# A change to a kernel

A Trainium2 kernel in Tile. Each change is traced through the code before it is run; then its result is given, and at the end why.

## The inputs

From the reference program:

~~~python
D_MODEL = 1024
BATCH = 1
SEQ = 256
DEPTH = 2
GRID_W = 64
CTX_LEN = 256
NORM_EPS = 1e-6
FFN_DIM = 4 * D_MODEL
HEAD_DIM = 64
RWKV_DIM = D_MODEL // 2
RWKV_HEADS = RWKV_DIM // HEAD_DIM
DECAY_LORA = 64
AAA_LORA = 64
GATE_LORA = 128
RWKV_COLS = 3 * RWKV_DIM + DECAY_LORA + AAA_LORA + GATE_LORA
RWKV_GN_EPS = 64e-5
DIFF_V = 2 * HEAD_DIM
DIFF_HEADS = (D_MODEL // 2) // DIFF_V
DIFF_QK = DIFF_HEADS * 2 * HEAD_DIM
DIFF_COLS = 2 * DIFF_QK + DIFF_HEADS * DIFF_V
HYB_IN = RWKV_COLS + DIFF_COLS
MIX_WIDTH = RWKV_DIM + DIFF_HEADS * DIFF_V
Q_BLOCK = 128
ROPE_BASE = 10000.0
ROPE_AXIS = HEAD_DIM // 2
D_INNER = 2 * D_MODEL
SSD_HEAD_DIM = 64
SSD_HEADS = D_INNER // SSD_HEAD_DIM
SSD_GROUPS = 8
SSD_HPG = SSD_HEADS // SSD_GROUPS
D_STATE = 128
CONV_W = 5
CONV_DIM = D_INNER + 2 * SSD_GROUPS * D_STATE
SSD_IN = D_INNER + CONV_DIM + SSD_HEADS
CHUNK = 128
N_EVEN = (DEPTH + 1) // 2
N_ODD = DEPTH // 2
kernel_name = "hybrid_rwkv7_diffattn_ssd_dit"
~~~

The reference program's inputs, by name, type and shape:

~~~text
x: float32 [1, 256, 1024]
c: float32 [1, 1024]
ctx: float32 [1, 256, 1024]
c_ctx: float32 [1024]
ada_w: float32 [2, 1024, 6144]
ada_b: float32 [2, 6144]
norm1_g: float32 [2, 1024]
norm2_g: float32 [2, 1024]
mlp_w1: float32 [2, 1024, 4096]
mlp_w2: float32 [2, 4096, 1024]
hy_w_in: float32 [1, 1024, 3328]
hy_w_out: float32 [1, 1024, 1024]
rwkv_mu: float32 [1, 1792]
rwkv_w0: float32 [1, 2, 512]
rwkv_w_up: float32 [1, 2, 64, 512]
rwkv_a0: float32 [1, 2, 512]
rwkv_a_up: float32 [1, 2, 64, 512]
rwkv_g_up: float32 [1, 128, 512]
rwkv_k_k: float32 [1, 512]
rwkv_k_a: float32 [1, 512]
rwkv_r_k: float32 [1, 8, 64]
rwkv_ln_w: float32 [1, 512]
rwkv_ln_b: float32 [1, 512]
diff_lq1: float32 [1, 64]
diff_lk1: float32 [1, 64]
diff_lq2: float32 [1, 64]
diff_lk2: float32 [1, 64]
diff_subln_g: float32 [1, 128]
ssd_w_in: float32 [1, 1024, 6176]
ssd_conv_w: float32 [1, 5, 4096]
ssd_conv_b: float32 [1, 4096]
ssd_dt_bias: float32 [1, 2, 32]
ssd_a_log: float32 [1, 2, 32]
ssd_d: float32 [1, 32]
ssd_norm_g: float32 [1, 2048]
ssd_w_out: float32 [1, 2048, 1024]
norm_f_g: float32 [1024]
~~~

## The kernel

This version passes the check below. Parts that the changes do not touch are left out, as marked.

~~~python
from contextlib import ExitStack
from itertools import chain, islice
import concourse.bass as bass
import concourse.tile as tile
from concourse import mybir
F32 = mybir.dt.float32
F32R = mybir.dt.float32r
I32 = mybir.dt.int32
AF = mybir.ActivationFunctionType
ALU = mybir.AluOpType
AX = mybir.AxisListType
PSUM = bass.MemoryType.PSUM
DRAM = bass.MemoryType.DRAM
ADD, SUB, MUL, MIN, MAX = ALU.add, ALU.subtract, ALU.mult, ALU.min, ALU.max
D = 1024
T = 256
NT = 512
EPS = 1e-6
GN_EPS = 64e-5
LAM0 = 0.8 - 0.6
NEG_E = -0.6065306597126334
PK = {}
# ... lines 23 to 30 left out
NPK = _o
def _cols(spec):
    d, o = {}, 0
    for n, w in spec:
        d[n] = (o, w)
        o += w
    return d, o
CT, NCT = _cols((("id", 128), ("ones", 128), ("bones", 128), ("mf", 128), ("mb", 128), ("cm", 256)))
CA, NCA = _cols((("perm", 128), ("cos", 256), ("sin", 256)))
CS, NCS = _cols((("trif", 128), ("trib", 128), ("strf", 128), ("strb", 128)))
def build(ctx: ExitStack, tc, xT, cT, pk_d, ct_d, ca_d, cs_d, lora_d, gup_d, cb_d, ada_w, adaT, w_in, w_out, w1, w2,
# ... lines 42 to 44 left out
    def dump(name, ap):
        if dbg is not None and name in dbg:
            nc.sync.dma_start(out=dbg[name], in_=ap)
    const = ctx.enter_context(tc.tile_pool(name="const", bufs=1))
    main = ctx.enter_context(tc.tile_pool(name="main", bufs=1))
    gen = ctx.enter_context(tc.tile_pool(name="gen", bufs=2))
    cm = ExitStack()
    mid = cm.enter_context(tc.tile_pool(name="mid", bufs=1, side="right"))
    dram = ctx.enter_context(tc.tile_pool(name="dram", bufs=1, space=DRAM))
    def ps_pools(stack, *bufs, names=("mm", "g", "ch")):
        for n, b in zip(names, bufs):
            PS[n] = stack.enter_context(tc.tile_pool(name=f"ps_{n}", bufs=b, space=PSUM, reuse_waits="tile"))
    PS = {}
    def mm(o, l, r, start=True, stop=True):
        pe.matmul(o, lhsT=l, rhs=r, start=start, stop=stop)
    def tt(o, a, b, op):
        dve.tensor_tensor(o, a, b, op)
    def ts(o, a, s1, op0, s2=None, op1=None):
        if op1 is None:
            dve.tensor_scalar(o, a, s1, None, op0)
        else:
            dve.tensor_scalar(o, a, s1, s2, op0, op1)
    def stt(o, a, s, b, op0, op1):
        dve.scalar_tensor_tensor(o, a, s, b, op0, op1)
    def actf(o, i, f, scale=1.0, bias=0.0, **kw):
        act.activation(out=o, in_=i, func=f, scale=scale, bias=bias, **kw)
    def psm(shape, name="mm"):
        return PS["mm"].tile(shape, F32, name=name, tag="mm")
    def psg(shape, name="g"):
        return PS["g"].tile(shape, F32, name=name, tag="g")
    def psc(shape, name="ch"):
        return PS["ch"].tile(shape, F32, name=name, tag="ch")
    pk = const.tile([128, NPK], F32, name="pk")
    nc.sync.dma_start(out=pk, in_=pk_d)
    ct = const.tile([128, 256], F32, name="ct")
    nc.sync.dma_start(out=ct, in_=ct_d[:, 0:256])
    def PV(n):
        o, w = PK[n]
        return pk[:, o:o + w]
    ident, ones = ct[:, 0:128], ct[:, 128:256]
    def rsqrt(x, scale, eps, n, tag):
        y, xh, t = (gen.tile([128, n], F32, name="nw_" + k, tag=tag + k) for k in "yxt")
# ... lines 87 to 89 left out
        for _ in range(3):
# ... lines 91 to 100 left out
    def w_raw_tile(shape):
        return wpool.tile(shape, F32, name="wraw", tag="raw", bufs=3)
    def w_raw(view, shape, q=nc.sync):
        r = w_raw_tile(shape)
        q.dma_start(out=r, in_=view)
        return r
    def w_split(raw, shape, eng=dve, cp=False):
        h = wpool.tile(shape, F32R, name="wh", tag="wh", bufs=3)
        l = wpool.tile(shape, F32R, name="wl", tag="wl", bufs=3)
        if cp:
            pool.tensor_copy(h, raw)
        else:
            actf(h, raw, AF.Copy)
        eng.tensor_tensor(l, raw, h.bitcast(F32), SUB)
        return h, l
    def kview(w):
        return w.rearrange("(p j) n -> p j n", j=8)
    def fview(w):
        return w.rearrange("(j p) n -> p j n", p=128)
    def w_tiles(view, c0, n, eng=dve, npool=0, ncp=0):
        for b in range(0, n, 128):
            w = min(128, n - b)
            yield w_split(w_raw(view[:, :, c0 + b:c0 + b + w], [128, 8, w]), [128, 8, w],
                          pool if b < 128 * npool else eng, b < 128 * ncp)
    def gemm(ps, wt, rh, rl, n0, n1, k0=0, start=True, stop=True):
        h, l = wt
        for k in range(8):
            st, sp = start and k == 0, stop and k == 7
            mm(ps, h[:, k], rh[:, k0 + k, n0:n1], st, False)
            mm(ps, h[:, k], rl[:, k0 + k, n0:n1], False, False)
            mm(ps, l[:, k], rh[:, k0 + k, n0:n1], False, sp)
    csil = const.tile([128, 8, 32], F32, name="csil")
    cth = const.tile([128, 16], F32, name="cth")
# ... lines 134 to 137 left out
    mods = [const.tile([128, 6, 2, 8], F32, name=f"mods{l}") for l in range(2)]
    def ada(jobs, alloc, w, ahead=3, q=None):
        tiles = [(l, m, j, c) for l, m in jobs for j in range(8) for c in range(0, D, w)]
        raws = []
        n = w // 8
        def load():
            if tiles:
                l, m, j, c = tiles.pop(0)
                r = alloc([128, w], "araw")
                (nc.sync if q is None else q).dma_start(
                    out=r, in_=ada_w.rearrange("(p j) n -> p j n", j=8)[:, j, m * D + c:m * D + c + w])
                raws.append(r)
        for _ in range(ahead):
            load()
        for l, m in jobs:
            bank = psc([128, 512], "adaps")
            ps, pm = bank[:, 0:256].rearrange("p (a f) -> p a f", a=2), bank[:, 256:272].rearrange("p (j s) -> p j s", s=2)
            for j in range(8):
                for c in range(0, 128, n):
                    r = raws.pop(0).rearrange("p (f j) -> p j f", j=8)
                    for g in range(4):
                        mm(ps[32 * g:32 * g + 32, :, c:c + n], csil[:, j], r[:, g::4], j == 0 and c == 0, j == 7 and c + n == 128)
                    load()
                yield
            row = gen.tile([128, 2, 128], F32, name="adarow", tag="adarow", bufs=1)
            actf(row, ps, AF.Copy)
            for a in range(2):
                mm(pm[:, 4 * a:4 * a + 4], row[:, a], ident.rearrange("p (g e) -> p g e", e=32)[:, :, 0:2])
            o = PK["adab"][0] + l * 48 + m * 8
            bias = pk[:, o:o + 8].unsqueeze(1).to_broadcast([128, 2, 8])
            tt(mods[l][:, m], pm.rearrange("p j s -> p s j"), bias, ADD)
            yield
    def ada_rows(jobs, p, bufs, ahead, q, W):
        cb = p.tile([128, 2, D], F32, name="cb")
# ... lines 172 to 182 left out
        def load():
            if tiles:
                m, j, c = tiles.pop(0)
                raws.append(p.tile([128, W], F32, name="arow", tag="arow", bufs=bufs))
                q.dma_start(out=raws[-1], in_=adaT[m][:, j, c:c + W])
        for _ in range(ahead):
            load()
        yield
        for l, m, ns in jobs:
            sums = gen.tile([128, 2, 8, n], F32, name="asum", tag="asum", bufs=1)
# ... lines 193 to 204 left out
            tt(o, sums[:, 0:ns, :, 0], pk[:, b:b + 8].unsqueeze(1).to_broadcast([128, ns, 8]), ADD)
    def run(*gs):
        while True:
            for g, n in gs:
                for _ in range(n):
                    if next(g, g) is g and g is gs[0][0]:
                        return
    def norm_acc(p, n):
        return [p.tile([128, T], F32, name=f"acc{n}"), None, 0]
    def norm_add(acc, x):
        a, _, n = acc
        acc[2] += 1
        if n == 0:
            actf(a, x, AF.Square)
        else:
            sq = gen.tile([128, T], F32, name="sq", tag="sq" if n < 7 else "nap", bufs=2)
            actf(sq, x, AF.Square)
            if n < 7:
                tt(a, a, sq, ADD)
            else:
                acc[1] = sq
    def norm_rstd(acc):
        ps = psg([128, 2], "nps")
        for i, a in enumerate(acc[0:2]):
            for q in range(2):
                mm(ps[:, q:q + 1], a[:, q * 128:q * 128 + 128], ones[:, 0:1], i == 0 and q == 0, i == 1 and q == 1)
        r = rsqrt(ps, 1.0 / D, EPS, 2, "nr")
        pb = psg([128, T], "npb")
        for q in range(2):
            mm(pb[:, q * 128:q * 128 + 128], r[:, q:q + 1].to_broadcast([128, 128]), ident)
        return pb
    def norm(x, accs, l, gname, m_sh, m_sc, hh, hl, ss, eng=dve):
        g = PV(gname)[:, l * 8:l * 8 + 8]
        pbs, gs = {}, {}
        for s in ss:
            pbs[s] = norm_rstd(accs[s])
            gs[s] = gen.tile([128, 8], F32, name="gs", tag="gs", bufs=2)
            stt(gs[s], mods[l][:, m_sc, s], 1.0, g, ADD, MUL)
        for j in range(8):
            yield
            for s in ss:
                c = slice(s * T, s * T + T)
                t = gen.tile([128, T], F32, name="nap", tag="nap", bufs=2)
                stt(t, x[s][:, j], gs[s][:, j:j + 1], pbs[s], MUL, MUL)
                sh = mods[l][:, m_sh, s, j:j + 1]
                actf(hh[:, j, c], t, AF.Identity, bias=sh)
                eng.scalar_tensor_tensor(hl[:, j, c], t, sh, hh[:, j, c].bitcast(F32), ADD, SUB)
    def halloc():
        hh = main.tile([128, 8, NT], F32R, name="hh", tag="hh")
        hl = main.tile([128, 8, NT], F32R, name="hl", tag="hl")
        return hh, hl
    def residual(ps, x, l, m, j, accs=None, dst=None, ss=None):
        dst = dst or x
        for i, s in enumerate(ss or range(len(x))):
            stt(dst[s][:, j], ps[:, i * T:i * T + T], mods[l][:, m, s, j:j + 1], x[s][:, j], MUL, ADD)
            if accs is not None:
                norm_add(accs[s], dst[s][:, j])
    E2 = [slice(0, 64), slice(64, 128)]
    Q = lambda d, b: slice(64 * d + 32 * b, 64 * d + 32 * b + 32)
    with ExitStack() as c1:
# ... lines 265 to 267 left out
        reg = c1.enter_context(tc.tile_pool(name="reg", bufs=1))
        cr = reg.tile([128, NCT - 256], F32, name="cr")
        def CV(n):
            o, w = CT[n]
            return cr[:, o - 256:o - 256 + w]
        def r4(shape, name):
            return reg.tile(shape, F32, name=name, tag="r4", bufs=6)
        wv = kview(w_in)
        todo, ready = [], []
        def w_unit():
            w_ahead(3)
            return ready.pop(0)
        def w_ahead(n):
            while todo and len(ready) < n:
                v, c, k, eng = todo.pop(0)
                r, h, l = (reg.tile([128, 4, 128], dt, name=nm, tag=nm, bufs=b)
                           for nm, dt, b in (("rw", F32, 3), ("rh", F32R, 3), ("rl", F32R, 3)))
                nc.sync.dma_start(out=r, in_=v[:, k:k + 4, c:c + 128])
                actf(h, r, AF.Copy)
                eng.tensor_tensor(l, r, h.bitcast(F32), SUB)
                ready.append((h, l))
        def unit(ps, ah, al, k0, start, stop, c=slice(0, NT), wt=None):
            h, l = wt or w_unit()
            for k in range(4):
                mm(ps, h[:, k], ah[:, k0 + k, c], start and k == 0, False)
                mm(ps, h[:, k], al[:, k0 + k, c], False, False)
                mm(ps, l[:, k], ah[:, k0 + k, c], False, stop and k == 3)
        def in_half(ps, i):
            unit(ps, hh, hl, 4 * i, i == 0, i == 1)
        def enqueue(v, cols, ks=(0, 4), engs=(pool,)):
            todo.extend((v, c, k, engs[i % len(engs)]) for i, c in enumerate(cols) for k in ks)
        for k in (0, 4):
            enqueue(wv, [1536, 512], (k,), (dve,))
        enqueue(wv, [0, 1024], (0, 4), (dve,))
        for hp in range(1, 4):
            enqueue(wv, [512 + 128 * hp, 128 * hp, 1024 + 128 * hp], (0, 4), (dve,))
        enqueue(wv, [1664], (0, 4), (dve,))
        for hd in range(4):
            enqueue(wv, [1792 + 512 * i + 128 * hd for i in range(3)])
        def split(src, hi, lo):
            actf(hi, src, AF.Copy)
            tt(lo, src, hi.bitcast(F32), SUB)
        with tc.tile_pool(name="x0", bufs=1) as xp:
            x0 = [xp.tile([128, 8, T], F32, name=f"x0{s}") for s in range(2)]
            nc.sync.dma_start(out=x0[0], in_=xT)
            nc.sync.dma_start(out=x0[1], in_=cT)
            i = iter(range(16))
            araw = lambda sh, n: r4(sh, n) if next(i) % 3 else xp.tile(sh, F32, name=n, tag="araw", bufs=3)
            run((ada([(0, 0), (0, 1)], araw, D), 1))
            w_ahead(3)
            hh, hl = halloc()
            gs = {}
            for s in range(2):
                acc = norm_acc(xp, s)
                for j in range(8):
                    norm_add(acc, x0[s][:, j])
                pb = norm_rstd(acc)
                for j in range(8):
                    tt(x0[s][:, j], x0[s][:, j], pb, MUL)
                gs[s] = gen.tile([128, 8], F32, name="gs", tag="gs", bufs=2)
                stt(gs[s], mods[0][:, 1, s], 1.0, PV("n1")[:, 0:8], ADD, MUL)
            for j in range(8):
                for s in range(2):
                    c = slice(s * T, s * T + T)
                    t = gen.tile([128, T], F32, name="nap", tag="nap", bufs=2)
                    m_ = gs[s][:, j:j + 1], mods[0][:, 0, s, j:j + 1]
                    actf(hh[:, j, c], x0[s][:, j], AF.Identity, scale=m_[0], bias=m_[1])
                    ts(t, x0[s][:, j], m_[0], MUL, m_[1], ADD)
                    tt(hl[:, j, c], t, hh[:, j, c].bitcast(F32), SUB)
        dump("mods0", mods[0][:, 0:2])
        dump("hh", hh.bitcast(F32))
        dump("hl", hl.bitcast(F32))
        mixd = dram.tile([128, 8, NT], F32, name="mixd")
        bond = [dram.tile([128, 4, T], F32, name=f"bond{i}") for i in range(2)]
        gated = dram.tile([128, 4, NT], F32, name="gated")
        vtd = dram.tile([NT, 512], F32, name="vtd")
        ard = dram.tile([128, 2, 4, 512], F32, name="ard")
        bkd = dram.tile([128, 4, 1024], F32, name="bkd")
        scr = [[dram.tile([128, 1024], F32, name=f"{n}scr{i}") for n in "LZY"] for i in range(2)]
        def ar_tile(p, name):
            return p.tile([128, 2, 4, 4, 2, 64], F32, name="AR", tag=name)
        def bk_tile(p, name):
            return p.tile([128, 4, 4, 4, 64], F32, name="BK", tag=name)
        R1, R0 = dict(AR=ar_tile(mid, "ar"), BK=bk_tile(mid, "bk")), {}
        for i, R in enumerate((R0, R1)):
            R["PC"] = reg.tile([128, 2, 4, 4], F32, name=f"PC{i}")
            R["TT"] = reg.tile([128, 4, 8, 64], F32, name=f"TT{i}")
        def rwkv_T(R, s, eng):
            L_, Z_, Y_ = scr[s]
            TT = R["TT"]
# ... lines 358 to 365 left out
            Z = r4([128, 32, 32], "Z")
# ... lines 367 to 370 left out
            for q in range(31):
                n, m = 31 - q, q + 1
                tb = reg.tile([128, 256], F32, name="tb", tag="tb", bufs=1)
# ... lines 374 to 382 left out
            ZX = r4([128, 4, 8, 32], "ZX")
# ... lines 384 to 414 left out
        ca = reg.tile([128, NCA], F32, name="ca")
        nc.sync.dma_start(out=ca, in_=ca_d)
        with tc.tile_pool(name="prep", bufs=1) as pp:
            def ring(name, shape, bufs):
                return pp.tile(shape, F32, name=name, tag=name, bufs=bufs)
            lora = pp.tile([128, 1024], F32, name="lora")
            nc.sync.dma_start(out=lora, in_=lora_d)
            gup = pp.tile([128, 512], F32, name="gup")
            nc.sync.dma_start(out=gup, in_=gup_d)
            sm = pp.tile([128, 60], F32, name="sm")
            w0h, a0h, kkh, kah, ka1, rkh = sm[:, 0:8], sm[:, 8:16], sm[:, 16:20], sm[:, 20:24], sm[:, 24:28], sm[:, 28:32]
            mu1, muh = sm[:, 32:46], sm[:, 46:60]
            ts(mu1, PV("mu"), -1.0, MUL, 1.0, ADD)
            ts(muh, PV("mu"), 0.5, MUL)
            ts(w0h, PV("w0"), 0.5, MUL)
            ts(a0h, PV("a0"), 0.5, MUL)
            ts(kkh, PV("kk"), 0.5, MUL)
            ts(kah, PV("ka"), 0.5, MUL)
            ts(ka1, PV("ka"), -0.5, MUL, 1.0, ADD)
            ts(rkh, PV("rk"), 0.5, MUL)
            wda = pp.tile([128, NT], F32, name="wda")
            sg = pp.tile([128, NT], F32, name="sg")
            e1s = [pp.tile([128, 2, 4, 66], F32, name=f"e1{i}") for i in range(2)]
# ... lines 438 to 441 left out
            rot = [0]
            def bank():
                rot[0] += 1
                return PS["x"].tile([128, NT], F32, name="inps", tag="x") if rot[0] % 3 == 0 else psm([128, NT], "inps")
            def shiftmix(n, o, ps=None):
                if ps is None:
                    ps = bank()
                    in_half(ps, 0)
                    yield
                    in_half(ps, 1)
                p3 = lambda a: a.rearrange("p (s t) -> p s t", s=2)
                actf(o, ps, AF.Identity, scale=mu1[:, n:n + 1])
                for i, j in ((slice(0, T - 1), slice(1, T)), (slice(1, T), slice(0, T - 1))):
                    stt(p3(o)[:, :, j], p3(ps)[:, :, i], muh[:, n:n + 1], p3(o)[:, :, j], MUL, ADD)
            def kk_norm(hp, k):
                sq = ring("smq", [128, NT], 2)
                actf(sq, k, AF.Square, scale=PV("kk")[:, hp:hp + 1])
                nps = psg([128, 4, 2], "kkps")
                for q in range(4):
                    mm(nps[:, q], sq[:, q * 128:q * 128 + 128], CV("bones")[:, 0:128:64])
                yield
                rn = rsqrt(nps.rearrange("p q e -> p (q e)"), 1.0, 1e-12, 8, "kn")
                kb = psg([128, NT], "kkb")
                for q in range(4):
                    for e in range(2):
                        mm(kb[E2[e], q * 128:q * 128 + 128], rn[:, 2 * q + e:2 * q + e + 1].to_broadcast([128, 64]),
                           ident)
                kk2 = ring("kk2", [128, NT], 2)
                stt(kk2, k, kkh[:, hp:hp + 1], kb, MUL, MUL)
                kks.append(kk2)
                yield
            def v_tok(hp, v):
                vp = psg([128, 4, 128], "vp")
                for q in range(4):
                    pe.transpose(vp[:, q], v[:, q * 128:q * 128 + 128], ident)
                vt = ring("vtk", [128, 4, 128], 2)
                actf(vt, vp, AF.Copy)
                nc.scalar.dma_start(
                    out=vtd.rearrange("(q p) c -> p q c", p=128)[:, :, hp * 128:hp * 128 + 128], in_=vt)
            def stream(hp, s, krv):
                R = (R0, R1)[s]
# ... lines 483 to 487 left out
                if s == 1:
                    AR, BK = R["AR"][:, :, hp], R["BK"][:, hp]
                else:
                    AR, BK = r4([128, 2, 4, 2, 64], "ARs"), r4([128, 4, 4, 64], "BKs")
# ... lines 492 to 540 left out
                bsum = gen.tile([128, T], F32, name="bsum", tag="sq", bufs=2)
                pool.tensor_tensor(bsum, km_[:, 0], km_[:, 1], ADD)
                stt(bsum, bsum, rkh[:, hp:hp + 1], r_, MUL, MUL)
                bp = psg([128, T], "bp")
                mm(bp, CV("bones"), bsum)
                bo = reg.tile([128, T], F32, name="bo", tag="bo", bufs=2)
                tt(bo, v_, bp, MUL)
                nc.sync.dma_start(out=bond[s][:, hp], in_=bo)
            def gate(hp):
                gp = psg([128, NT], "gt")
                mm(gp, gup[:, hp * 128:hp * 128 + 128], sg)
                gs_ = ring("smq", [128, NT], 2)
                actf(gs_, gp, AF.Copy)
                nc.scalar.dma_start(out=gated[:, hp], in_=gs_)
            def units():
                p2 = [bank() for _ in range(2)]
                for i in range(2):
                    for ps in p2:
                        in_half(ps, i)
                    yield
                yield from shiftmix(12, wda, p2.pop(0))
                actf(wda[0:64], wda[0:64], AF.Tanh)
                yield
                for hp in range(4):
                    krvs.append([])
                    for sec in (1, 0, 2):
                        krvs[hp].append(ring("krv", [128, NT], 6))
                        yield from shiftmix(4 * sec + hp, krvs[hp][-1], p2.pop() if p2 else None)
                        yield
                yield from shiftmix(13, sg)
                actf(sg, sg, AF.Tanh, scale=0.5)
                ts(sg, sg, 0.5, MUL, 0.5, ADD)
                yield
                for _ in range(2):
                    early.append(psm([128, NT], "inps"))
                    for i in range(2):
                        in_half(early[-1], i)
                        yield
            krvs, kks, early = [], [], []
            T1, T0 = rwkv_T(R1, 1, dve), rwkv_T(R0, 0, dve)
            after = {}
            step = lambda g, n=1: lambda: [next(g, None) for _ in range(n)]
            for hp in range(4):
                K = (lambda hp: (yield from kk_norm(hp, krvs[hp][0])))(hp)
                S1, S0 = ((lambda hp, s: (yield from stream(hp, s, krvs[hp])))(hp, s) for s in (1, 0))
                for u, f in ((2, step(S1)), (3, step(K)), (4, step(K)), (5, step(S0)), (6, step(S1)),
                             (7, lambda hp=hp: v_tok(hp, krvs[hp][2])), (8, step(S1)), (8, step(S0)), (10, step(S0))):
                    after.setdefault(2 + 6 * hp + u, []).append(f)
            for hp in range(4):
                after.setdefault(28 + hp, []).append(lambda hp=hp: gate(hp))
            after[26].append(step(T1))
            after[27].append(step(T1, 31))
            after[31].append(step(T0))
            A = ada([(0, m) for m in range(2, 5)], lambda sh, n: ring("arow", sh, 4), 512, 3, (None, nc.scalar)[0])
            with ExitStack():
# ... lines 596 to 605 left out
        at = c1.enter_context(tc.tile_pool(name="at", bufs=1, reuse_waits="tile"))
        S = at.tile([128, 2, 4, 2, 64], F32, name="S")
        pool.memset(S.rearrange("p d h e v -> p (d h e v)"), 0.0)
        def rwkv_pre(R, s, st, G):
            chs = (st, 3 - st)
            G["tok"] = r4([128, 2, 4, 128], "tok")
            UV = G["UV"] = at.tile([128, 2, 8, 64], F32, name="UV", tag="UV", bufs=2)
# ... lines 613 to 631 left out
        def rwkv_step(R, st, G, s):
            chs = (st, 3 - st)
            UV = G["UV"]
# ... lines 635 to 647 left out
            r_ = at.tile([128, 8, 64], F32, name="r_", tag="r_")
# ... lines 649 to 685 left out
        def rwkv_chain():
            G = {}
            yield from rwkv_pre(R1, 1, 0, G)
            for i in range(8):
                R, st, s = (R1, i, 1) if i < 4 else (R0, i - 4, 0)
                if st == 0:
                    R["Y"] = at.tile([128, 2, 8, 64], F32, name="Y", tag=f"Y{s}")
# ... lines 693 to 696 left out
                P = rwkv_pre(R1 if j < 4 else R0, int(j < 4), j % 4, Gn) if j < 8 else iter(())
# ... lines 698 to 701 left out
                G = Gn
        def load_r0():
            R0["AR"], R0["BK"] = ar_tile(main, "hh"), bk_tile(main, "hl")
            for d in range(2):
                nc.sync.dma_start(out=R0["AR"][:, d].rearrange("p h c i t -> p (h c i t)"),
                                  in_=ard[:, d].rearrange("p h n -> p (h n)"))
                nc.sync.dma_start(out=R0["BK"][:, 2 * d:2 * d + 2].rearrange("p h c i t -> p (h c i t)"),
                                  in_=bkd[:, 2 * d:2 * d + 2].rearrange("p h n -> p (h n)"))
        def rwkv_ln(R, i):
            Y = R["Y"][:, i]
            sm8 = lambda n: gen.tile([128, 8], F32, name=n, tag=n)
# ... lines 713 to 717 left out
            sq = at.tile([128, 8, 64], F32, name="lnsq", tag="r_")
# ... lines 719 to 724 left out
        def rwkv_out(R, s):
            cs_ = slice(s * T, s * T + T)
            for hp in range(4):
# ... lines 728 to 732 left out
                t1 = reg.tile([128, T], F32, name="ot", tag="ot", bufs=2)
                bo = gen.tile([128, T], F32, name="bo", tag="nap", bufs=2)
                ga_ = gen.tile([128, T], F32, name="ga_", tag="sq", bufs=2)
# ... lines 736 to 746 left out
        pa = ca_.enter_context(tc.tile_pool(name="pa", bufs=1, reuse_waits="tile"))
        def ring(name, shape, bufs):
            return pa.tile(shape, F32, name=name, tag=name, bufs=bufs)
        AV = lambda n: ca[:, CA[n][0]:CA[n][0] + CA[n][1]]
        lam = pa.tile([128, 4], F32, name="lam")
        sub8 = pa.tile([128, 1], F32, name="sub8")
        ts(sub8, PV("sub"), 1.0 - LAM0, MUL)
        pv = PV("lam")
        lp = pa.tile([128, 2, 64], F32, name="lamp")
# ... lines 756 to 761 left out
        H = {}
        def proj(hd):
            qT, kT, qr, vt = H[hd] = [ring(n, sh, 2) for n, sh in (
                ("qT", [128, NT]), ("kT", [128, NT]), ("qr", [128, T]), ("vt", [128, 4, 128]))]
            def rope(dst, o):
                rp = psg([128, T], "rope")
                mm(rp, AV("perm"), dst[:, 0:T])
                t = gen.tile([128, T], F32, name="rt", tag="nap", bufs=2)
                tt(t, rp, AV("sin"), MUL)
                tt(o, dst[:, 0:T], AV("cos"), MUL)
                tt(o, o, t, ADD)
# ... lines 773 to 790 left out
        def att_a(hd, s, qi):
            qT, kT, qr, vt = H[hd][:4]
            k0 = NT - (NT if s == 0 else T)
            P = []
# ... lines 795 to 800 left out
            for m in range(2):
                sc = scs[m]
                st_ = gen.tile([128, 4], F32, name="st_", tag=f"st{m}")
# ... lines 804 to 815 left out
        def att_b(hd, s, qi, p0):
            wp = psg([128, 4, 128], "awt")
            ks = slice(0 if s == 0 else 2, 4)
            for k in range(4)[ks]:
                pe.transpose(wp[:, k], p0[:, k * 128:k * 128 + 128], ident)
            wt_ = ring("awt", [128, 4, 128], 2)
            actf(wt_[:, ks], wp[:, ks], AF.Copy)
            return wt_
        def att_c(hd, s, qi, wt_):
            vt = H[hd][3]
            if (s, qi) == (1, 0):
                H[hd] += [ring("O", [128, 2, 2, 128], 2), gen.tile([128, 4], F32, name="ssq", tag="ssq")]
            O, ssq = H[hd][4:]
            op = psg([128, 128], "aop")
            k0 = 0 if s == 0 else 2
            for k in range(k0, 4):
                mm(op, wt_[:, k], vt[:, k], k == k0, k == 3)
            actf(O[:, s, qi], op, AF.Copy)
            junk = reg.tile([128, 128], F32, name="junk", tag="junk")
            actf(junk, O[:, s, qi], AF.Square, accum_out=ssq[:, 2 * s + qi:2 * s + qi + 1])
        def att_d(hd):
            O, ssq = H[hd][4:]
            r = rsqrt(ssq, 1.0 / 128, EPS, 4, "an")
            for s in range(2):
                for qi in range(2):
                    i = 2 * s + qi
                    ts(O[:, s, qi], O[:, s, qi], r[:, i:i + 1], MUL)
        def att_e(hd):
            O = H[hd][4]
            op = psg([128, NT], "aot")
            for i in range(4):
                pe.transpose(op[:, i * 128:i * 128 + 128], O[:, i // 2, i % 2], ident)
            t1 = ring("at1", [128, NT], 1)
            ts(t1, op, sub8, MUL)
            nc.sync.dma_start(out=mixd[:, 4 + hd], in_=t1)
        def attention():
# ... lines 852 to 854 left out
            P = iter(())
            for i in range(len(us) + 3):
                if i < len(us) and i % 4 == 0:
                    for c in P:
                        yield c
                    P = proj(i // 4 + 1) if i < 12 else iter(())
# ... lines 861 to 873 left out
        def merge(main_, fill, share):
            b = 0.0
            for _ in main_:
                b += share
                while b > 0:
                    c = next(fill, None)
                    if c is None:
                        break
                    b -= c
        def mix_in(ks):
            for k in ks:
                c = slice(T if k < 4 else 0, NT)
                ma = aw.tile([128, NT], F32, name="ma", tag="ma", bufs=2)
                nc.sync.dma_start(out=ma[:, c], in_=mixd[:, k, c])
                split(ma[:, c], mh[:, k, c], ml[:, k, c])
                yield 0
        kept = {}
        def out_proj(k0, js, ss=(0, 1)):
            n = T * len(ss)
            for j in js:
                ps = psm([128, n], "wo")
                wt = kept.pop(j, None) or w_unit()
                if ss == (1,) and j > 4:
                    kept[j] = wt
                unit(ps, mh, ml, k0, True, True, slice(ss[0] * T, ss[0] * T + n), wt)
                residual(ps, X, 0, 2, j, nrm if k0 == 0 else None, None, ss)
                if ss == (0,):
                    w_ahead(len(ready) + 1)
                yield 2.6 * len(ss) / 2
        F = attention()
        C = rwkv_chain()
# ... lines 905 to 920 left out
        mh = mid.tile([128, 8, NT], F32R, name="mh", tag="ar")
        ml = mid.tile([128, 8, NT], F32R, name="ml", tag="bk")
        xm = cm.enter_context(tc.tile_pool(name="xm", bufs=1, side="right", reuse_waits="tile"))
        X = [xm.tile([128, 8, T], F32, name=f"x{s}") for s in range(2)]
# ... lines 925 to 927 left out
        aw = c1.enter_context(tc.tile_pool(name="aw", bufs=1, reuse_waits="tile"))
        wov = fview(w_out)
        def w_out_tiles():
            for j in range(0, 8, 2):
                enqueue(wov, (128 * j, 128 * j + 128), (4,))
                enqueue(wov, (128 * j, 128 * j + 128), (0,))
            yield from mix_in(range(4, 8))
            yield from out_proj(4, (0, 1))
            yield from mix_in(range(4))
            yield from out_proj(0, (0, 1), (1,))
            for j in range(2, 8, 2):
                yield from out_proj(4, (j, j + 1))
                yield from out_proj(0, (j, j + 1), (1,))
        W = w_out_tiles()
# ... lines 942 to 964 left out
    wpool = ctx.enter_context(tc.tile_pool(name="w", bufs=2, reuse_waits="tile"))
    def gemm_first(pss, wts, rh, rl, n, lat_norm=None):
        m = n % NT or T
        def prods(ps, wt, k, c, start, stop):
            if len(wt) == 1:
                if k % 2:
                    for i, b in enumerate((rh, rl)):
                        for j in (k - 1, k):
                            mm(ps[32 * (j % 4):32 * (j % 4) + 32, c], wt[0][:, j], b[:, j, c].bitcast(F32),
                               start and i == 0, stop and i == 1)
                return
            for i, (a, b) in enumerate(((0, rh), (0, rl), (1, rh))):
                mm(ps[:, c], wt[a][:, k], b[:, k, c], start and i == 0, stop and i == 2)
# ... lines 978 to 986 left out
    def mlp(l, x, pool_, hh, hl, accs, lat_norm=None, rstd=None, dst=None, fill=None, next_norm=None):
# ... lines 988 to 991 left out
        def m1(c, n=0):
            if c > 3:
                return
            if c not in hid:
                p, th, tl = (pool_, f"hid_h{c % 2}", f"hid_l{c % 2}") if c % 2 or l else (mid, "ar", "bk")
                hid[c] = [p.tile([128, 8, nt], F32R, name="hid", tag=t) for t in (th, tl)]
# ... lines 998 to 1004 left out
            for ps, (i, _) in zip(pss, its):
                r = pool_.tile([128, nt], F32, name="relu", tag="relu", bufs=3)
                if rstd is None:
                    actf(r, ps, AF.Relu)
                else:
                    sh = gen.tile([128, 1], F32, name="sh", tag="sh", bufs=3)
# ... lines 1011 to 1013 left out
                h, q = hid[c][0][:, i], pool_.tile([128, nt], F32, name="sqr", tag="sqr", bufs=2)
# ... lines 1015 to 1054 left out
    late = ctx.enter_context(tc.tile_pool(name="late", bufs=1, reuse_waits="tile"))
    xl = late.tile([128, 8, T], F32, name="xl")
    cx = ExitStack()
    xcp = cx.enter_context(tc.tile_pool(name="xcp", bufs=1, reuse_waits="tile"))
    xc = xcp.tile([128, 8, T], F32, name="xc")
    nrm = [norm_acc(xcp, s) for s in range(2)]
    with tc.tile_pool(name="mlp0", bufs=1, reuse_waits="tile") as mp:
        AD = ada_rows([(0, 5, 2), (1, 0, 2), (1, 1, 2)] + [(1, m, 1) for m in range(2, 6)], mp, 2, 2, (nc.sync, nc.gpsimd, nc.scalar)[0], 512)
        h2 = []
        def next_norm(s):
            if s:
                h2[:] = halloc()
            yield from norm([xl, xc], nrm, 1, "n1", 0, 1, *h2, (s,), (dve, pool)[0 >> s & 1])
# ... lines 1068 to 1070 left out
    X = [xl, xc]
    dump("x2", xl)
    hh, hl = h2
    ORDER = "abeababeab"
    sv = kview(s_in)
    ov = [fview(s_out[i * 1024:i * 1024 + 1024]) for i in range(2)]
    E = lambda i: (dve, pool)[i]
# ... lines 1078 to 1084 left out
    def w_next():
        while specs and len(split_) < 1 + 1:
            split_.extend(w_tiles(*specs.pop(0)))
        return split_.pop(0)
# ... lines 1089 to 1092 left out
    with ExitStack() as c1:
        sp = c1.enter_context(tc.tile_pool(name="ssd", bufs=1, reuse_waits="tile"))
        cst = sp.tile([128, NCS], F32, name="cst")
        nc.sync.dma_start(out=cst, in_=cs_d)
        SV = lambda n: cst[:, CS[n][0]:CS[n][0] + CS[n][1]]
        yg = sp.tile([128, 16, T], F32, name="yg")
        dts = sp.tile([128, 4, 64], F32, name="dts")
        om = sp.tile([128, 2, 64], F32, name="om")
        cst_tok = sp.tile([128, 2, 64], F32, name="cst_tok")
        csd = dram.tile([64, T], F32, name="csd")
        cwh = sp.tile([128, 160], F32, name="cwh")
        cbh = sp.tile([128, 32], F32, name="cbh")
        ts(cwh, PV("cw"), 0.5, MUL)
        ts(cbh, PV("cb"), 0.5, MUL)
        def t1k(shape, name, **kw):
            return sp.tile(shape, F32, name=name, tag="t1k", bufs=4)
        def t2k(shape, name, **kw):
            return sp.tile(shape, F32, name=name, tag="t2k", bufs=4)
        ps = done.pop(0)
        sel = sp.tile([128, 32], F32, name="sel")
# ... lines 1113 to 1122 left out
        actf(e, e, AF.Exp, scale=-1.0)
# ... lines 1124 to 1134 left out
        av = sp.tile([128, 64], F32, name="av")
# ... lines 1136 to 1154 left out
        omL, eT = (sp.tile([128, 64], F32, name=n) for n in ("omL", "eT"))
# ... lines 1156 to 1168 left out
        def conv(ps, t, o, ns):
            p3 = lambda a: a.rearrange("p (s t) -> p s t", s=ns)
            a = t2k([128, ns * T], "cva")
            w = lambda k: cwh[:, 5 * t + k:5 * t + k + 1]
            actf(a, ps, AF.Identity, scale=w(2), bias=cbh[:, t:t + 1])
            for d in (-2, -1, 1, 2):
                i, j = slice(max(d, 0), T + min(d, 0)), slice(max(-d, 0), T - max(d, 0))
                stt(p3(a)[:, :, j], p3(ps)[:, :, i], w(d + 2), p3(a)[:, :, j], MUL, ADD)
            th = t2k([128, ns * T], "cvt")
            actf(th, a, AF.Tanh)
            stt(o, th, 1.0, a, ADD, MUL)
        def stage_a(g):
            BT = sp.tile([128, NT], F32, name="BT", tag="BT", bufs=2)
            CT_ = sp.tile([128, T], F32, name="CT_", tag="CT_", bufs=2)
            xs = sp.tile([128, 2, NT], F32, name="xs", tag="xs", bufs=2)
            sz = sp.tile([128, 2, T], F32, name="sz", tag="sz", bufs=2)
# ... lines 1185 to 1211 left out
        def decays(g):
            cs = sp.tile([128, 2, 4, T], F32, name="csb", tag="csb", bufs=1)
            nc.sync.dma_start(
                out=cs, in_=csd.rearrange("(d h) t -> d h t", d=2)[:, 4 * g:4 * g + 4].partition_broadcast(128))
            eL = sp.tile([128, 2, 2, T], F32, name="eL", tag="eL", bufs=2)
# ... lines 1217 to 1220 left out
            Rs = [sp.tile([128, 2, 4, 128], F32, name="R", tag="R", bufs=4) for _ in range(2)]
# ... lines 1222 to 1233 left out
        def stage_b(g):
# ... lines 1235 to 1242 left out
            CB = sp.tile([128, 2, 2, 128], F32, name="CB", tag="CB", bufs=1)
            for d in range(2):
                tt(CB[:, d], cb, SV(("trif", "trib")[d]).unsqueeze(1).to_broadcast([128, 2, 128]), MUL)
            xd = sp.tile([128, 2, 2, 256], F32, name="xd", tag="xd", bufs=1)
            xo = sp.tile([128, 2, 2, 256], F32, name="xo", tag="xo", bufs=1)
            xw = sp.tile([128, 2, 256], F32, name="xw", tag="xw", bufs=1)
# ... lines 1249 to 1269 left out
            H = sp.tile([128, 2, 2, 256], F32, name="H", tag="H", bufs=2)
# ... lines 1271 to 1281 left out
            for i in range(2):
# ... lines 1283 to 1303 left out
                yield
        def group_norm(gs):
            n = 2 * len(gs)
            np_ = psg([128, n], "gn")
# ... lines 1308 to 1324 left out
        for g in range(8):
            A, B = stage_a(g + 1) if g < 7 else iter(()), stage_b(g)
            E_ = decays(g + 1) if g < 7 else iter(())
# ... lines 1328 to 1333 left out
            if g == 6:
                yh = main.tile([128, 16, T], F32R, name="yh", tag="hh")
                yl = main.tile([128, 16, T], F32R, name="yl", tag="hl")
# ... lines 1337 to 1343 left out
    X = [xl]
    accs = [norm_acc(late, i) for i in range(2)]
    with tc.tile_pool(name="mlp1", bufs=1, reuse_waits="tile") as mp:
        hh, hl = (mp.tile([128, 8, T + 2], F32R, name=n, tag=n) for n in ("uh", "ul"))
        rstd = mp.tile([128, T], F32, name="rstd")
        gs = mp.tile([128, 8], F32, name="gs1")
# ... lines 1350 to 1363 left out
    ot = main.tile([128, 8, T], F32, name="ot", tag="hl")
# ... lines 1365 to 1368 left out
    pb = norm_rstd(accs[1])
    pbs = main.tile([128, T], F32, name="pbs", tag="hh")
# ... lines 1371 to 1378 left out
def _np_consts():
# ... lines 1380 to 1382 left out
    def put(n, a):
        for spec, c in tabs:
            if n in spec:
                o, w = spec[n]
                c[:a.shape[0], o:o + w] = a
    p = np.arange(128)[:, None]
    put("id", np.eye(128, dtype=f))
    put("id64", np.tile(np.eye(64, dtype=f), (2, 1)))
# ... lines 1391 to 1418 left out
    put("cm", np.tile((np.arange(256) % 64 != 0).astype(f)[None], (128, 1)))
# ... lines 1420 to 1425 left out
def _layout(inp):
# ... lines 1427 to 1430 left out
    def put(n, a):
        o, w = PK[n]
        pk[:, o:o + w] = a
    pj = lambda v: v.reshape(-1, 128, 8).transpose(1, 0, 2).reshape(128, -1)
    jp = lambda v: v.reshape(-1, 128).T
    rep = lambda v: np.tile(v.reshape(1, -1), (128, 1))
# ... lines 1437 to 1457 left out
    def cols(w):
        r, n = w.shape
        return np.ascontiguousarray(w.reshape(r, 128, 8).transpose(0, 2, 1)).reshape(r, n)
# ... lines 1461 to 1464 left out
    arrs = dict(
        xT=tr(g["x"][0]), cT=tr(g["ctx"][0]), pk=pk, ct=ct, ca=ca, cs=cs, lora=lora, gup=g["rwkv_g_up"][0],
        cb=np.tile(np.concatenate([g["c"].reshape(-1), g["c_ctx"].reshape(-1)]), (128, 1)),
# ... lines 1468 to 1471 left out
def kernel(**inputs):
# ... lines 1473 to 1477 left out
    for name, a in _layout(inputs).items():
        arrays[f"in_{name}_dram"] = a
        args.append(nc.dram_tensor(f"in_{name}_dram", a.shape, mybir.dt.from_np(a.dtype), kind="ExternalInput").ap())
    args.append(nc.dram_tensor("out_0_dram", (128, 8, T), F32, kind="ExternalOutput").ap())
# ... lines 1482 to 1488 left out
~~~

## The check

Each version is built for the chip and then run in the instruction-level simulator with its race detector on. The run must end, and the outputs must be finite and agree with the reference within bounds. A version can fail by a data race, a semaphore race, a deadlock, NaN or inf, wrong values, a read of memory that it has not written, or a refusal by the build. The simulator fills memory that was never written with NaN and refuses most reads of bytes that still belong to an earlier tile. Tile gives a tile its slot at its first write; tiles of one tag take their slots in the order in which the code first writes them, while other ready work may be reordered; a deadlock over slots is found when the kernel is built.

## Change 1, to the kernel above

~~~diff
--- before.py
+++ after.py
@@ -273,15 +273,15 @@
         def r4(shape, name):
             return reg.tile(shape, F32, name=name, tag="r4", bufs=6)
         wv = kview(w_in)
-        todo, ready = [], []
+        todo, ready, raws_ = [], [], []
         def w_unit():
             w_ahead(3)
             return ready.pop(0)
         def w_ahead(n):
             while todo and len(ready) < n:
                 v, c, k, eng = todo.pop(0)
-                r, h, l = (reg.tile([128, 4, 128], dt, name=nm, tag=nm, bufs=b)
-                           for nm, dt, b in (("rw", F32, 3), ("rh", F32R, 3), ("rl", F32R, 3)))
+                r, h, l = (raws_.pop(0) if raws_ and nm == "rw" else reg.tile([128, 4, 128], dt, name=nm, tag=nm, bufs=3)
+                           for nm, dt in (("rw", F32), ("rh", F32R), ("rl", F32R)))
                 nc.sync.dma_start(out=r, in_=v[:, k:k + 4, c:c + 128])
                 actf(h, r, AF.Copy)
                 eng.tensor_tensor(l, r, h.bitcast(F32), SUB)
@@ -297,8 +297,8 @@
         def enqueue(v, cols, ks=(0, 4), engs=(pool,)):
             todo.extend((v, c, k, engs[i % len(engs)]) for i, c in enumerate(cols) for k in ks)
         for k in (0, 4):
-            enqueue(wv, [1536, 512], (k,), (dve,))
-        enqueue(wv, [0, 1024], (0, 4), (dve,))
+            enqueue(wv, [1536, 512, 0], (k,), (dve,))
+        enqueue(wv, [1024], (0, 4), (dve,))
         for hp in range(1, 4):
             enqueue(wv, [512 + 128 * hp, 128 * hp, 1024 + 128 * hp], (0, 4), (dve,))
         enqueue(wv, [1664], (0, 4), (dve,))
@@ -307,32 +307,62 @@
         def split(src, hi, lo):
             actf(hi, src, AF.Copy)
             tt(lo, src, hi.bitcast(F32), SUB)
+        rot = [0]
+        def bank():
+            rot[0] += 1
+            return PS["x"].tile([128, NT], F32, name="inps", tag="x") if rot[0] % 3 == 0 else psm([128, NT], "inps")
+        x0 = mid.tile([128, 2, 8, T], F32, name="x0", tag="ar")
+        pv_ = mid.tile([128, 2, 4, NT], F32R, name="pv_", tag="bk")
+        bsb = reg.tile([128, 3, 2], F32, name="bsb")
         with tc.tile_pool(name="x0", bufs=1) as xp:
-            x0 = [xp.tile([128, 8, T], F32, name=f"x0{s}") for s in range(2)]
-            nc.sync.dma_start(out=x0[0], in_=xT)
-            nc.sync.dma_start(out=x0[1], in_=cT)
+            for s, v in enumerate((xT, cT)):
+                nc.sync.dma_start(out=x0[:, s], in_=v)
+            er = xp.tile([128, 6, 4, 128], F32, name="er")
+            raws_.extend(er[:, i] for i in range(6))
             i = iter(range(16))
             araw = lambda sh, n: r4(sh, n) if next(i) % 3 else xp.tile(sh, F32, name=n, tag="araw", bufs=3)
-            run((ada([(0, 0), (0, 1)], araw, D), 1))
+            A = ada([(0, 1), (0, 0)], araw, D)
+            run((islice(A, 5), 1))
             w_ahead(3)
+            run((islice(A, 4), 1))
             hh, hl = halloc()
-            gs = {}
+            gs = []
             for s in range(2):
                 acc = norm_acc(xp, s)
                 for j in range(8):
-                    norm_add(acc, x0[s][:, j])
+                    norm_add(acc, x0[:, s, j])
                 pb = norm_rstd(acc)
                 for j in range(8):
-                    tt(x0[s][:, j], x0[s][:, j], pb, MUL)
-                gs[s] = gen.tile([128, 8], F32, name="gs", tag="gs", bufs=2)
+                    tt(x0[:, s, j], x0[:, s, j], pb, MUL)
+                gs.append(gen.tile([128, 8], F32, name="gs", tag="gs", bufs=2))
                 stt(gs[s], mods[0][:, 1, s], 1.0, PV("n1")[:, 0:8], ADD, MUL)
             for j in range(8):
                 for s in range(2):
                     c = slice(s * T, s * T + T)
+                    g = gs[s][:, j:j + 1]
+                    ph, pl = (pv_[:, 0, j - 4, c], pv_[:, 1, j - 4, c]) if j > 3 else (hh[:, j, c], hl[:, j, c])
+                    actf(ph, x0[:, s, j], AF.Copy, scale=g)
+                    stt(pl, x0[:, s, j], g, ph.bitcast(F32), MUL, SUB)
+            p3 = [bank() for _ in range(3)]
+            for ps in p3:
+                unit(ps, hh, hl, 0, True, False)
+                run((islice(A, 3), 1))
+            run((A, 1))
+            w_ahead(3)
+            bps = psg([128, 3, 2], "bps")
+            for t in range(3):
+                for k in range(8):
+                    mm(bps[:, t], er[:, 3 * (k // 4) + t, k % 4], mods[0][:, 0, :, k], k == 0, k == 7)
+            actf(bsb, bps, AF.Copy)
+            for ps in p3:
+                unit(ps, pv_[:, 0], pv_[:, 1], 0, False, True)
+            for j in (0, 1, 2, 3, 4, 5, 6, 7):
+                for s in range(2):
+                    c = slice(s * T, s * T + T)
                     t = gen.tile([128, T], F32, name="nap", tag="nap", bufs=2)
                     m_ = gs[s][:, j:j + 1], mods[0][:, 0, s, j:j + 1]
-                    actf(hh[:, j, c], x0[s][:, j], AF.Identity, scale=m_[0], bias=m_[1])
-                    ts(t, x0[s][:, j], m_[0], MUL, m_[1], ADD)
+                    actf(hh[:, j, c], x0[:, s, j], AF.Identity, scale=m_[0], bias=m_[1])
+                    ts(t, x0[:, s, j], m_[0], MUL, m_[1], ADD)
                     tt(hl[:, j, c], t, hh[:, j, c].bitcast(F32), SUB)
         dump("mods0", mods[0][:, 0:2])
         dump("hh", hh.bitcast(F32))
@@ -439,20 +469,21 @@
                 e = e.rearrange("p d c t -> p (d c) t")
                 pool.memset(e[:, :, 0:1], 1.0)
                 pool.memset(e[:, :, 65:66], 1.0)
-            rot = [0]
-            def bank():
-                rot[0] += 1
-                return PS["x"].tile([128, NT], F32, name="inps", tag="x") if rot[0] % 3 == 0 else psm([128, NT], "inps")
-            def shiftmix(n, o, ps=None):
-                if ps is None:
+            def shiftmix(n, o):
+                if p3:
+                    i, ps = 3 - len(p3), p3.pop(0)
+                    for s in range(2):
+                        c = slice(s * T, s * T + T)
+                        actf(ps[:, c], ps[:, c], AF.Identity, bias=bsb[:, i, s:s + 1])
+                else:
                     ps = bank()
                     in_half(ps, 0)
                     yield
                     in_half(ps, 1)
-                p3 = lambda a: a.rearrange("p (s t) -> p s t", s=2)
+                v3 = lambda a: a.rearrange("p (s t) -> p s t", s=2)
                 actf(o, ps, AF.Identity, scale=mu1[:, n:n + 1])
                 for i, j in ((slice(0, T - 1), slice(1, T)), (slice(1, T), slice(0, T - 1))):
-                    stt(p3(o)[:, :, j], p3(ps)[:, :, i], muh[:, n:n + 1], p3(o)[:, :, j], MUL, ADD)
+                    stt(v3(o)[:, :, j], v3(ps)[:, :, i], muh[:, n:n + 1], v3(o)[:, :, j], MUL, ADD)
             def kk_norm(hp, k):
                 sq = ring("smq", [128, NT], 2)
                 actf(sq, k, AF.Square, scale=PV("kk")[:, hp:hp + 1])
@@ -553,19 +584,18 @@
                 actf(gs_, gp, AF.Copy)
                 nc.scalar.dma_start(out=gated[:, hp], in_=gs_)
             def units():
-                p2 = [bank() for _ in range(2)]
-                for i in range(2):
-                    for ps in p2:
-                        in_half(ps, i)
-                    yield
-                yield from shiftmix(12, wda, p2.pop(0))
+                yield
+                yield
+                yield from shiftmix(12, wda)
                 actf(wda[0:64], wda[0:64], AF.Tanh)
                 yield
                 for hp in range(4):
                     krvs.append([])
                     for sec in (1, 0, 2):
                         krvs[hp].append(ring("krv", [128, NT], 6))
-                        yield from shiftmix(4 * sec + hp, krvs[hp][-1], p2.pop() if p2 else None)
+                        if hp == 0 and sec == 0:
+                            yield
+                        yield from shiftmix(4 * sec + hp, krvs[hp][-1])
                         yield
                 yield from shiftmix(13, sg)
                 actf(sg, sg, AF.Tanh, scale=0.5)
~~~

### Trace

1. Hunks in order.
- `w_ahead` takes the raw slot from `raws_` while that list holds views, else from tag `rw`.
- The queue of weight units becomes k=0: 1536, 512, 0; k=4: the same; then 1024.
- `rot`/`bank` move before the prologue. `x0` moves to `mid` tag `ar`. `pv_` takes `mid` tag `bk`. `bsb` joins `reg`, and `er` joins the x0 pool.
- `ada` runs job (0,1) first and is consumed in slices. The first three projections run on scaled but unshifted data, and a bias `bps` is formed.
- `shiftmix` takes its banks from `p3` and adds `bsb`. `units` gets bare yields.

2. Shapes of the reused tags. `x0` holds 2·8·256 = 4096 words, and `ar_tile` 2·4·4·2·64 = 4096. `pv_` holds 2·4·512 = 4096, and `bk_tile` 4·4·4·64 = 4096. Both tags keep 16384 bytes. The x0 pool loses 16384 bytes and gains 6·4·128·4 = 12288, so it shrinks. `reg` gains 24 bytes before padding; the total cannot be formed.

3. Does `ada` stop where the code thinks? A job yields once per j and once after the `mods` write: 9 yields. `islice(A, 5)` takes j=0..4, and `islice(A, 4)` takes j=5,6,7 and the final one. `islice` raises at its limit without pulling another item, and `run` returns on the sentinel. So `mods[0][:, 1]` is written before `stt(gs[s], mods[0][:, 1, s], ...)`. Three `islice(A, 3)` take the 9 yields of job (0,0), and `run((A, 1))` ends it. Thus `mods[0][:, 0]` precedes `bps`.

4. Does `araw` still see its iterator? The lambda reads build-level `i`. While A lives, the new build-level loops bind s, j, ps, t, k, and `raws_.extend(er[:, i] for i in range(6))` has its own scope. `i` survives, and sixteen loads use sixteen numbers. Tags: loads 0,3,6,... go to `araw`, the others to `r4` with 6 slots. Each load follows the consumption of an earlier j, with three ahead, so no slot waits on a later reader.

5. Weight units by hand. `w_ahead(3)` makes units 0,1,2 in er[0..2]. The first loop: call one pops 0; call two makes 3 and pops 1; call three makes 4 and pops 2. Then `w_ahead(3)` makes unit 5. `rh`/`rl` have 3 slots: unit 3 reuses unit 0's, whose matmuls are already emitted; unit 4 reuses unit 1's, unit 5 unit 2's. All six `er` blocks are written before the bias matmuls. The second loop pops 3, then makes 6 and pops 4, then makes 7 and pops 5. Units 6 and 7 find `raws_` empty and use `rw`; they are column 1024 with k=0 and 4. The next non-`p3` projection is sec 2 of head pair 0, column 1024, which fits.

6. Are banks and columns paired? p3[0] gets 1536, p3[1] 512, p3[2] 0. `shiftmix` is called with 12, then 4 (sec 1), then 0 (sec 0), in that order. `i, ps = 3 - len(p3), p3.pop(0)` evaluates left to right: 0, 1, 2. `bsb[:, i]` is read before the later loop rebinds `i`, and the old lambda is now `v3`, so `p3` is not local.

7. Accumulation. The first unit sets start at k=0 and leaves the group open; the second, with start False, ends with stop. Between them PE writes only the `ada` bank, the other two projection banks and, after them, `bps`, all separate tiles. The Trainium skill's PSUM page says a start clears bits only in its own 2 KiB bank and quadrants, so the open groups keep theirs. In `bps`, the start of t=1 clears the bits of t=0, whose group is finished; data stays.

8. Is the algebra right? The full input is x·g + shift. The first half uses hh/hl j=0..3, the second `pv_[:, 0, j-4]`, indexed 0..3 by k0=0. `pl` is x·g minus `ph`. The bias sums W block k against `mods[0][:, 0, :, k]` for k=0..7; `er[:, 3 * (k // 4) + t, k % 4]` gives unit t for k<4 and 3+t above, matching step 5. The output pair is indexed by s, and `shiftmix` adds it per half of T before mixing. Shift mixing is applied to the sum, as before.

9. Overwrites. The last loop rewrites hh/hl j=0..3 after the first units read them; Tile tracks that write after read. hh j=4..7 is first written there, before any `in_half`. `gs` has two slots for two values and stays live through both loops. The eighth square takes `nap`, but is read by `norm_rstd` before the loop with `t` tiles.

10. Operand rules. `actf(ph, ..., AF.Copy, scale=g)` has a [128,1] scale and an immediate bias; the skill's ScalarE page allows either kind for scale. The bias matmul has F32 on both sides, with moving size 2. The in-place ACT add reads and writes fp32 PSUM, which is a 4-byte write, and Tile orders it before the next ACT and DVE readers. `bsb` is written by ACT from `bps` before use.

11. Does `units` keep its cadence? Old: two yields, `shiftmix(12)` with none, one; sec 1 one; sec 0 an inner one plus one. New: two, none, one; one; explicit yield plus one. The counts match, so the `after` slots see the same writes.

12. PSUM slots. `rot` gives mm, mm, x, the same kinds as old calls 1 to 3. No printed `psm` falls between the `p3` creation and its use. Where `PS["x"]` is opened is left out (265-267 or 596-605); an opening after the prologue would stop the build. The bare `with ExitStack():` binds no stack of its own for a pool, which leans toward the early place, but does not prove it.

13. Tag `ar`: the last read of `x0` is in the last prologue loop, and the first write of `R1["AR"]` comes in `stream` afterwards. `bk` is freed after the second units. Neither reader depends on the later tile, so no cycle forms.

14. Weighing: no fault follows from the printed lines. The riskiest new access is the bias matmul reading `er` as raw weights; it is closed by the `w_ahead(3)` just before it, which fills the sixth block, and by `run((A, 1))`. What remains is the unseen opening of pool `x` and the small growth of `reg`. The forecast is a pass.

Verdict before the run: it passes the check (chance of passing: 84 in 100).

### Result

The version passed the check. It also gave the right result on a Trainium2 chip.

## Why change 1 passed

A near version read memory that it had not written, or went out of bounds:

~~~text
RuntimeError: Attempt to read data for sbuf tensor er_105 (id: 16) accessed memory that's uninitialized
~~~

From that version to this one:

~~~diff
--- before.py
+++ after.py
@@ -349,4 +349,5 @@
                 run((islice(A, 3), 1))
             run((A, 1))
+            w_ahead(3)
             bps = psg([128, 3, 2], "bps")
             for t in range(3):
~~~

The bias loop reads all six raw views: `er[:, 3 * (k // 4) + t, k % 4]` reaches er[5] at t=2, k=4 to 7. The prologue's `w_ahead(3)` fills er[0..2]. In the first projection loop the first `w_unit` makes nothing and pops unit 0, the second makes unit 3 and pops 1, and the third makes unit 4 and pops 2. Two units, 3 and 4, are then ready, and er[5] has no DMA yet. The added `w_ahead(3)` traces unit 5's `nc.sync.dma_start(out=r, ...)` into that view before the bias matmuls, and Tile orders those reads after the write.

The near version lacks only this line. Unit 5 would then be made inside the second loop, after `bps` was traced. The message names `er` as uninitialized, and the count leaves er[5] as the only unwritten block; the message does not name the block. The rule comes from the check: a version can fail by a read of memory that it has not written, and the bias matmul's read here is refused.

The other risks also close. The views leave `raws_` in the order of `todo`, so each view holds the unit that the index formula expects. The three open groups sit in separate PSUM tiles, so a start elsewhere cannot clear their bits.

The trace in hindsight. The forecast was right. Step 5 decided it: it counted units 3 and 4 made in the first loop and unit 5 made by the extra `w_ahead(3)`. Step 8 matched those six views to the index formula, and step 14 named this read as the riskiest. Step 12 rested on left-out lines and leaned on a guess about where `PS["x"]` is opened; the pass settles that it is open before `bank()` is first called. Step 2 left the `reg` total unformed, and the pass settles that it fits. The chip run adds that the result is right there.

To carry over. When a change reads prefetch buffers directly, beside the queue that fills them, count the fills traced up to that read and compare them with the highest index read; a queue that refills before each pop can leave the last view unwritten.
